# A change to a kernel

A Trainium2 kernel in Tile. Each change is traced through the code before it is run; then its result is given, and at the end why.

## The inputs

From the reference program:

~~~python
D_MODEL = 1024
BATCH = 1
SEQ = 1024
DEPTH = 1
DEC_BATCH = 1
DEC_SEQ = 256
PAST_LEN = 128
N_META = 16
ATTN_WIDTH = 512
HYENA_WIDTH = D_MODEL - ATTN_WIDTH
N_HEADS = 4
QK_NOPE = 128
QK_ROPE = 64
V_HEAD = ATTN_WIDTH // N_HEADS
Q_LORA = 256
KV_LORA = 128
ROPE_BASE = 10000.0
Q_BLOCK = 128
HYENA_ORDER = 2
SHORT_CONV = 3
FILTER_EMB = 33
FILTER_BANDS = (FILTER_EMB - 1) // 2
FILTER_HIDDEN = 64
N_FILTERS = HYENA_ORDER * 2 * HYENA_WIDTH
DECAY_TARGET = 1e-2
FAST_DECAY_PCT = 0.3
SLOW_DECAY_PCT = 1.5
D_FF = 4 * D_MODEL
NORM_EPS = 1e-6
IN_COLS = Q_LORA + KV_LORA + QK_ROPE + (HYENA_ORDER + 1) * HYENA_WIDTH
kernel_name = "hymba_mla_hyena_encoder"
~~~

The reference program's inputs, by name, type and shape:

~~~text
x_prompt: float32 [1, 1024, 1024]
x_sample: float32 [1, 256, 1024]
meta_tokens: float32 [16, 1024]
pre_mix_g: float32 [1, 1024]
w_in: float32 [1, 1024, 1984]
q_norm_g: float32 [1, 256]
w_uq: float32 [1, 256, 768]
kv_norm_g: float32 [1, 128]
w_ukv: float32 [1, 128, 1024]
conv_w: float32 [1, 3, 1536]
f_w1: float32 [1, 33, 64]
f_b1: float32 [1, 64]
f_freq: float32 [1, 64]
f_w2: float32 [1, 64, 64]
f_b2: float32 [1, 64]
f_w3: float32 [1, 64, 2048]
f_decay: float32 [1, 2048]
hy_bias: float32 [1, 2, 512]
attn_out_g: float32 [1, 512]
hy_out_g: float32 [1, 512]
w_o: float32 [1, 1024, 1024]
post_mix_g: float32 [1, 1024]
pre_mlp_g: float32 [1, 1024]
w_ff1: float32 [1, 1024, 4096]
w_ff2: float32 [1, 4096, 1024]
post_mlp_g: float32 [1, 1024]
~~~

## The kernel

This version passes the check below. Parts that the changes do not touch are left out, as marked.

~~~python
import math
from contextlib import ExitStack, contextmanager
from itertools import chain
import numpy as np
import concourse.bacc as bacc
import concourse.bass as bass
import concourse.tile as tile
from concourse import mybir
from concourse.bass_utils import run_bass_kernel_spmd
from concourse.masks import make_identity
F32 = mybir.dt.float32
F32R = mybir.dt.float32r
# ... lines 13 to 15 left out
PSUM = bass.MemoryType.PSUM
DRAM = bass.MemoryType.DRAM
P = 128
D = 1024
LP, LS, NM = 1024, 256, 16
T = LP + NM + LS
TM = LP + LS
TZ = T + NM
C_META, C_S = LP, LP + NM
NH, DN, DR, DV = 4, 128, 64, 128
FF = 4096
EPS = 1e-6
NFC = 1024 + 256 + 64
# ... lines 29 to 32 left out
    hi = b.view(np.float32)
    lo = (np.asarray(x, np.float64) - hi.astype(np.float64)).astype(np.float32)
# ... lines 35 to 54 left out
        for n, res, col in ((2048, t % 8, t % 8), (512, t % 2, 8 + t % 2)):
# ... lines 56 to 106 left out
    kr = w_in[:, 384:448]
# ... lines 108 to 143 left out
G_PRE, G_ATT, G_HY, G_PMIX, G_PMLP, G_POST, G_Q, G_KV = 0, 8, 12, 16, 24, 32, 40, 42
# ... lines 145 to 147 left out
def mk(ap, dims):
    return bass.AP(tensor=ap.tensor, offset=ap.offset, ap=[ap.ap[0]] + [list(d) for d in dims])
# ... lines 150 to 162 left out
def run(gen):
    for _ in gen:
        pass
def merge(*gens):
    run(weave(*gens))
# ... lines 168 to 186 left out
RING, NR, NV = 4, 8, 5
PINNED = (mybir.EngineType.PE, mybir.EngineType.Activation, mybir.EngineType.DVE)
class Builder:
# ... lines 190 to 195 stand in the diff
    def later(self, n):
        if self.dbg.get("pp"): print("PRIO", self.tc.cur_priority, n)
# ... lines 198 to 200 left out
    def pool(self, st, name, bufs=1, **kw):
        if kw.get("space") != DRAM:
            kw["reuse_waits"] = "tile"
        return st.enter_context(self.tc.tile_pool(name=name, bufs=bufs, **kw))
    def mm3(self, out, ah, al, bh, bl, start, stop):
        mm = self.nc.tensor.matmul
# ... lines 207 to 212 stand in the diff
        return (eng or self.nc.vector).tensor_tensor(out, src, f(hi), op=ALU.subtract).ins
    def tt(self, out, a, b, op, eng=None):
        (eng or self.nc.vector).tensor_tensor(out, a, b, op=op)
    def stt(self, out, x, s, y, op0, op1, eng=None):
        (eng or self.nc.vector).scalar_tensor_tensor(out, x, s, y, op0=op0, op1=op1)
    def split_g(self, hi, lo, x, g):
        self.nc.scalar.activation(hi, x, AF.Copy, scale=g)
        self.stt(lo, x, g, f(hi), ALU.mult, ALU.subtract)
    def squares(self, srcs, n, pool, tag, eng=None, bufs=3):
        acc = None
        for s in srcs:
            q = pool.tile([P, n], F32, name="sq", tag=tag, bufs=bufs)
            self.nc.scalar.activation(q, s, AF.Square)
            if acc is not None:
                self.tt(q, q, acc, ALU.add, eng)
            acc = q
        return acc
    def rstd(self, acc, dim, n, pool, pp, ptag, tag, out, step=512):
        nc = self.nc
        for c in range(0, n, step):
            w = min(step, n - c)
            ps = pp.tile([P, 512], F32, name="nps", tag=ptag)
            nc.tensor.matmul(ps[:, :w], lhsT=self.ones, rhs=acc[:, c:c + w], start=True, stop=True)
# ... lines 236 to 257 stand in the diff
        with ExitStack() as st:
            cp = self.pool(st, "const")
            dr = self.pool(st, "dram", space=DRAM)
            self.cp = cp
            self.ones = cp.tile([P, P], F32, name="ones")
            nc.vector.memset(self.ones, 1.0)
            self.ident = cp.tile([P, P], F32, name="ident")
            make_identity(nc, self.ident)
            self.eps = cp.tile([P, 1], F32, name="eps")
# ... lines 267 to 272 left out
            nc.gpsimd.memset(self.cb, 0.0)
            D_ = lambda s, n: dr.tile(s, F32, name=n)
# ... lines 275 to 281 stand in the diff
            self.d_oa = [D_([P, TM], f"oa{i}") for i in range(4)]
            self.d_oh = [D_([P, TM], f"oh{i}") for i in range(4)]
            self.d_mix = D_([P, 8, TM], "d_mix")
            self.d_h = D_([P, 8, TM], "d_h")
# ... lines 286 to 298 left out
    def g(self, i):
        return self.gains[:, i:i + 1]
    def phase_a(self):
        tc, nc, a = self.tc, self.nc, self.a
        with ExitStack() as st:
# ... lines 304 to 310 left out
            rs = ap_.tile([P, T], F32, name="rs")
            cw = self.cp.tile([P, 12, 3], F32, name="cw")
            nc.scalar.dma_start(cw, a["conv_w"])
            h2 = hp.tile([P, NFC], F32R, name="h2")
            load = lambda ti, pool, n: [self.ring(pool, a["w_in"][ti, :, q * 4:q * 4 + 4].rearrange("p a b -> p (a b)"), n) for q in range(2)]
            with ExitStack() as s2:
# ... lines 317 to 323 left out
                for k in range(8):
# ... lines 325 to 329 left out
                    for i in range(2):
                        for c in range(3):
                            cs = slice(c * 432, c * 432 + 432)
                            wh, wl = w[i][k // 4][0][:, k % 4], w[i][k // 4][1][:, k % 4]
                            last = self.mm3(out[i][c][:, :432], wh, wl, ah[k][:, cs], al[k][:, cs], k == 0, k == 7)
# ... lines 335 to 337 left out
                    q = sp.tile([P, T], F32, name="sqx", bufs=2)
                    nc.scalar.activation(q, x, AF.Square)
                    if k:
                        self.tt(q, q, acc, ALU.add)
# ... lines 342 to 348 stand in the diff
                        cs = slice(c * 432, c * 432 + 432)
                        self.tt(u[:, cs], out[i][c][:, :432], rs[:, cs], ALU.mult)
                    nc.sync.dma_start(self.d_cq[i][:, :LP], u[:, :LP])
                    nc.sync.dma_start(self.d_cq[i][:, LP:], u[:, C_S:])
                for _ in mlp:
                    pass
# ... lines 355 to 370 stand in the diff
    def take(self, gen, n):
        for i in range(n):
            yield next(gen)
    def filter_mlp(self, sp, ps, h2):
        nc, a = self.nc, self.a
        H = NFC // 2
# ... lines 377 to 384 left out
        src, w, b = feat, w1, vec[:, 0:1]
# ... lines 386 to 411 left out
        order = [14, 15] + list(range(12))
        for i, ti in enumerate(order):
# ... lines 414 to 417 left out
                pt = ps.tile([P, 512], F32, name="pp", tag="mm")
# ... lines 419 to 435 left out
    def conv(self, u, cw, ti, up, last):
# ... lines 437 to 452 left out
        add(C_S + 1, C_S + 128, 127, w0)
        add(C_S, C_S - 1, 1, w0)
        add(C_S, C_S + 128, 128, w2)
        add(C_S + 128, C_S + 1, 127, w2)
# ... lines 457 to 464 stand in the diff
        for i, r in enumerate(order):
            b0 = bank(r)
            b1 = bank(r + 4)
            s = bp.tile([P, 512], F32, name="bs", bufs=2)
            nc.scalar.copy(s, b1)
            p[r] = bp.tile([P, 512], F32, name="bpq", bufs=8)
            q[r] = bp.tile([P, 512], F32, name="bpq", bufs=8)
            self.tt(p[r], b0, s, ALU.add)
            self.tt(q[r], b0, s, ALU.subtract)
# ... lines 474 to 482 stand in the diff
        out = write(0)
        pm(out((0, 0), (1, 0)), out((0, 4), (1, 4)), v(e0), v(o0))
        pm(out((0, 2), (1, 6)), out((0, 6), (1, 2)), v(e1), rev(o1))
        yield 1.0
        tp, tm, u_p, um = l2(), l2(), l2(), l2()
        pm(v(tp), v(tm), v(q[0]), rev(q[2]))
        pm(v(u_p), v(um), v(q[1]), rev(q[3]))
        ca = bp.tile([P, 512], F32, name="bs", bufs=2)
        cc = bp.tile([P, 512], F32, name="bs", bufs=2)
        pm(v(ca), v(cc), v(u_p), rev(um))
        s = math.sqrt(0.5)
        out = write(1)
        self.stt(out((0, 1), (1, 7)), v(ca), s, v(tp), ALU.mult, ALU.add)
        self.stt(out((0, 5), (1, 3)), v(ca), -s, v(tp), ALU.mult, ALU.add)
        self.stt(out((1, 5), (0, 3)), v(cc), s, rev(tm), ALU.mult, ALU.add)
        self.stt(out((1, 1), (0, 7)), v(cc), -s, rev(tm), ALU.mult, ALU.add)
        yield 1.0
        write(2)
    def filters(self, st, h2):
        nc, a = self.nc, self.a
        fp = self.pool(st, "f_const", 1)
        tp = self.pool(st, "f_taps", 2)
        bp = self.pool(st, "f_bf", 1)
        ps = self.pool(st, "f_ps", 2, space=PSUM)
# ... lines 507 to 514 left out
        for oh in range(4):
# ... lines 516 to 525 left out
            bias = fp.tile([1, 256], F32, name="bias")
# ... lines 527 to 567 left out
            def bank(r):
                rho = (8 - r) % 8
                return spectrum(0, r, rho, fc(r), fc(rho), 1.0)
# ... lines 571 to 577 stand in the diff
                fl = t.rearrange("p c m n -> p (c m) n")
                def out(x, y):
                    i, j = (4 * z[0] + z[1] // 2 for z in (x, y))
                    return mk(fl[:, i], [[(j - i) * 256, 2], [1, 256]])
# ... lines 582 to 584 left out
            s = bp.tile([P, 512], F32, name="bs", bufs=2)
            nc.scalar.copy(s, b1)
            kt = bp.tile([P, 2, 2, 256], F32, name="kspec")
# ... lines 588 to 594 stand in the diff
            for i in range(4):
                n = slice(i * 64, i * 64 + 64)
                c = slice(i * 128, i * 128 + 128)
                nc.tensor.matmul(pt[:, n], lhsT=w3h[:, c], rhs=h2[:, 1280:1344], start=True, stop=False)
# ... lines 599 to 606 left out
            for cc in range(2):
                ct = 2 * h + cc
                self.tt(self.cf[:, o, ct, :, 15:31], tv[:, 0, cc, :, 0], tv[:, 1, cc, :, 1], ALU.add)
                if o == 0:
                    self.tt(self.cb[:, ct, :, 15:31], tv[:, 1, cc, :, 0], tv[:, 0, cc, :, 1], ALU.add)
            yield 1.0
    def prep(self, st, pp):
# ... lines 614 to 637 stand in the diff
        self.hi(urh, raw)
# ... lines 639 to 672 stand in the diff
                    for k in range(2):
                        w = slice(k * 256 + j * 128, k * 256 + j * 128 + 128)
                        self.mm3(pt[:, :n], urh[:, w], url[:, w], cqh[:, k, c:c + n], cql[:, k, c:c + n], k == 0, k == 1)
# ... lines 676 to 682 stand in the diff
                self.tt(qr[:, c0:c0 + n], qr[:, c0:c0 + n], cos[:, c1:c1 + n], ALU.mult, g2)
# ... lines 684 to 691 stand in the diff
        scale = (DN + DR) ** -0.5
        main = ((0, 512), (512, 512), (1024, 256))
        self.rest, self.sz_stack = ExitStack(), ExitStack()
        with ExitStack() as st:
            self.keep = ExitStack()
            self.kept = self.pool(self.keep, "b_head0")
            hps = [self.kept]
# ... lines 699 to 705 stand in the diff
            R = lambda s, n: cp.tile(s, F32R, name=n)
            (ckh, ckl), (cqh, cql), (ukh, ukl), (uqh, uql) = self.ckv, self.cq, self.uk, self.uq
            qst = [R([P, TM], f"qst{h}") for h in range(NH)]
            krh, krl = R([P, T], "krh"), R([64, T], "krl")
            stage = lambda n: pw.tile([P, n], F32, name="stage", tag="prob", bufs=3)
            def load_qst(h):
# ... lines 712 to 722 stand in the diff
                if banks[0] < 8 and banks[0] % 2:
                    return pv.tile([P, 512], F32, name="po")
                return pv.tile([P, 512], F32, name="pv")
            def head_prep(h, res):
                hp = hps[h % 2]
                kh = hp.tile([P, T], F32R, name="kh")
                kl = hp.tile([P, T], F32R, name="kl")
                w = slice(h * 128, h * 128 + 128)
                for c in range(0, T, 432):
                    pt = bank()
                    self.mm3(pt[:, :432], ukh[:, w], ukl[:, w], ckh[:, c:c + 432], ckl[:, c:c + 432], True, True)
                    self.hi(kh[:, c:c + 432], pt[:, :432])
                    self.lo(kl[:, c:c + 432], pt[:, :432], kh[:, c:c + 432])
                    yield 0.7
                qh = hp.tile([P, TM], F32R, name="qnh")
                ql = hp.tile([P, TM], F32R, name="qnl")
                res.extend((kh, kl, qh, ql))
                if h:
                    load_qst(h)
                for c, n in main:
                    pt = bank()
                    for k in range(2):
                        self.mm3(pt[:, :n], uqh[:, k, w], uql[:, k, w], cqh[:, k, c:c + n], cql[:, k, c:c + n], k == 0, k == 1)
                    nc.scalar.activation(qh[:, c:c + n], pt[:, :n], AF.Copy, scale=scale)
                    self.stt(ql[:, c:c + n], pt[:, :n], scale, f(qh[:, c:c + n]), ALU.mult, ALU.subtract)
                    yield 1.0
                vh = hp.tile([P, 11, P], F32R, name="vh")
                vl = hp.tile([P, 11, P], F32R, name="vl")
                res.extend((vh, vl))
                w = slice(512 + h * 128, 512 + h * 128 + 128)
                for blocks in ((0, 1, 2, 3), (4, 5, 6, 7), (8, 9), (10,)):
                    pt = bank()
                    for i, b in enumerate(blocks):
                        c = b * 128 if b < 8 else (C_S + (b - 8) * 128 if b < 10 else C_META)
                        n = 128 if b < 10 else 16
                        self.mm3(pt[:n, i * 128:i * 128 + 128], ckh[:, c:c + n], ckl[:, c:c + n], ukh[:, w], ukl[:, w], True, True)
                    b0, nb = blocks[0], len(blocks)
                    n = 128 if b0 < 10 else 16
                    src = pt[:n, :nb * 128].rearrange("p (b d) -> p b d", d=128)
                    self.hi(vh[:n, b0:b0 + nb], src)
                    self.lo(vl[:n, b0:b0 + nb], src, vh[:n, b0:b0 + nb])
                    yield 0.8
# ... lines 765 to 817 left out
            def weigh(h, t, qp, pth, ptl, rcs):
# ... lines 819 to 834 left out
                (nc.gpsimd if h >= self.dbg.get("oq", 4) else nc.sync).dma_start(self.d_oa[h][:, qp * 256:qp * 256 + 256], ot)
                yield
            heads = [[] for _ in range(NH)]
# ... lines 838 to 851 stand in the diff
                    if i.engine == self.rope_end.engine:
                        self.after(i, self.rope_end)
            for i in self.last_conv:
                for x in ins[n0:]:
# ... lines 856 to 862 left out
            for i in range(n + 3):
                start = len(nc.cur_bb.bb.instructions)
                sm = tn = nothing
                if i < n:
                    h, qt = units[i]
# ... lines 868 to 874 stand in the diff
                    self.low.close()
                    self.wr = self.pool(self.rest, "f_w", 4, side="right")
                    sz = self.pool(self.sz_stack, "sz", 1, side="right")
# ... lines 878 to 913 left out
        ins = self.nc.cur_bb.bb.instructions
# ... lines 915 to 918 left out
    def after(self, i, prev):
        self.tc.add_manual_dep(i, prev.name, mybir.DependencyInfo(mybir.DependencyClass.NoSync, mybir.DependencyReason.DATA), reason="order")
    def pin(self, start):
        ins = self.nc.cur_bb.bb.instructions
        for i in list(ins[start:]):
            if i.engine in PINNED and i.name not in self.free:
                prev = self.pinned.get(i.engine)
                if prev is not None:
                    self.tc.add_manual_dep(i, prev, mybir.DependencyInfo(mybir.DependencyClass.NoSync, mybir.DependencyReason.DATA), reason="order")
# ... lines 928 to 949 left out
    def sample_path(self, wr, pr):
        with ExitStack() as st:
            ap_ = self.pool(st, "s_a", side="right")
            ah, al = ap_.tile([P, 8, 256], F32R, name="a2h"), ap_.tile([P, 8, 256], F32R, name="a2l")
            rs2 = ap_.tile([P, 256], F32, name="rs2")
# ... lines 955 to 961 stand in the diff
        nc = self.nc
        two = lambda: tp.tile([P, 512], F32, name="osq", tag="two", bufs=2)
        acc = None
# ... lines 965 to 972 left out
        rs = tp.tile([P, n], F32, name="ors")
# ... lines 974 to 982 left out
    def mix(self, tp, np_, pp, ptag, ring, c, n, out, late, normed=None):
        nc, a = self.nc, self.a
        ah, al, rs2 = out
        G = 512 // n
        cx = c if c < LP else C_S
        hl = lambda: (np_.tile([P, 8, n], F32R, name=x) for x in ("onh", "onl"))
        if normed is not None:
            on = np_.tile([P, 4, n], F32, name="on0")
# ... lines 991 to 993 left out
            for i, x in enumerate((on, normed)):
                d = slice(4 * i, 4 * i + 4)
                self.hi(h[:, d], x)
# ... lines 997 to 1008 stand in the diff
        acc = None
        pts = {}
        for m, q in sorted(((m, q) for m in range(0, 8, G) for q in range(2)), key=lambda x: x[0] + 2 * G * x[1] - x[1]):
# ... lines 1012 to 1014 left out
            for i in range(G):
                wh, wl = ring(a["w_o"][m + i, :, q * 4:q * 4 + 4].rearrange("p a b -> p (a b)"))
# ... lines 1017 to 1027 left out
        pt = pp.tile([P, 512], F32, name="nps", tag=ptag)
        for i in range(G):
            nc.tensor.matmul(pt[:, :n], lhsT=self.ones, rhs=acc[:, i * n:i * n + n], start=i == 0, stop=i == G - 1)
        rs = tp.tile([P, n], F32, name="ors")
        v, w = (tp.tile([P, 512], F32, name="rv", tag="two", bufs=2)[:, :n] for _ in range(2))
        self.root(pt[:, :n], D, v, w, rs)
        yield 1.0
# ... lines 1035 to 1041 stand in the diff
            for i in range(m, m + G):
                self.split_g(ah[:, i], al[:, i], t[:, i], self.g(G_PMLP + i))
            sq = tp.tile([P, 512], F32, name="wsq", tag="two", bufs=2)
            nc.scalar.activation(sq, t[:, m:m + G].rearrange("p a b -> p (a b)"), AF.Square)
            if acc is not None:
# ... lines 1047 to 1053 stand in the diff
            nc.scalar.copy(rs2, acc)
        def later(tp, pp, ptag="mm", tag="two", nb=2):
            pn = pp.tile([P, 512], F32, name="nps", tag=ptag)
            nc.tensor.matmul(pn[:, :n], lhsT=self.ones, rhs=rs2, start=True, stop=True)
            v, w = (tp.tile([P, 512], F32, name="rv", tag=tag, bufs=nb)[:, :n] for _ in range(2))
            self.root(pn[:, :n], D, v, w, rs2)
        late.append(later)
    def first_half(self, st, out, late):
        pp = self.pool(st, "w_ps", 6, space=PSUM)
# ... lines 1063 to 1077 stand in the diff
                yield 2.0
    def mlp_sample(self, st, wr, pp, ah, al, rs2, late):
        nc, a = self.nc, self.a
        ap_ = self.pool(st, "sm_acc", side="right")
        sp = self.pool(st, "sm_s", 2, side="right")
        acc = ap_.tile([P, 8, 256], F32, name="acc")
# ... lines 1084 to 1121 left out
        cur = []
        yield from ff1(0, cur)
        for g in range(8):
            nxt = []
            if g < 7:
                yield from ff1(g + 1, nxt)
            yield from ff2(g, cur)
            cur = nxt
# ... lines 1130 to 1137 stand in the diff
        rs = xp.tile([P, 256], F32, name="sum", bufs=1)
        nc.sync.dma_start(rs, self.d_sum)
        with self.tc.issue_after(self.last_pe):
            nc.tensor.matmul(pt[:, :256], lhsT=self.ones, rhs=rs, start=True, stop=True)
# ... lines 1142 to 1144 left out
        for m in range(0, 8, 2):
            y, x = (xp.tile([P, 2, 256], F32, name=n) for n in ("y", "x"))
            nc.sync.dma_start(y, self.d_ys[:, m:m + 2])
            nc.sync.dma_start(x, self.d_h[:, m:m + 2, LP:])
# ... lines 1149 to 1155 stand in the diff
        self.mc = [self.kept.tile([96, 5, 2, P], F32R, name=f"mc{i}", tag=("kh", "kl")[i]) for i in range(2)]
        self.fc = [self.kept.tile([P, 4, 2, P], F32, name=f"fc{i}", tag=("qnh", "qnl")[i]) for i in range(2)]
# ... lines 1158 to 1166 left out
        for cc in range(n):
# ... lines 1168 to 1174 left out
        mm = self.nc.tensor.matmul
# ... lines 1176 to 1182 left out
        pr = bp.tile([P, 16, 16], F32, name="cpr", bufs=1)
        s1 = 1 if front else -1
        self.tt(pr, mk(end, [[0, 16], [1, 16]]), mk(coef[:, 15:16], [[s1, 16], [-s1, 16]]), ALU.mult, nc.gpsimd)
        cs = bp.tile([P, 16], F32, name="csum", bufs=2)
        nc.vector.tensor_reduce(cs, pr, axis=AX.X, op=ALU.add)
# ... lines 1188 to 1190 left out
    def hyena_sample(self, rope, sz, bank):
# ... lines 1192 to 1197 left out
        zs = sz.tile([P, 4, 272], F32, name="zs", bufs=2)
        for c in range(4):
            nc.sync.dma_start(zs[:, c], self.d_u[0][c][:, C_S:TZ])
        for o in range(2):
# ... lines 1202 to 1208 left out
            outs = sz.tile([P, 4, 272], F32, name="outs", tag="zs", bufs=2) if o == 0 else self.kept.tile([P, 4, 256], F32, name="os", tag="vl")
# ... lines 1210 to 1228 left out
            def product(h, xf):
                ks = rope.tile([P, 2, 2, 256], F32, name="ks", tag="qst0")
                nc.sync.dma_start(ks, self.d_ks[o][h])
                yield from self.product(xf, ks, temp)
# ... lines 1233 to 1242 left out
            def fold(c):
                tail = lambda t: mk(t[:, c, 120:121], [[1, 8], [128, 2]])
                self.folded(sz, self.cf[:, o, c, 1], ends[:, c, 0, 0:1], True, tail(outs), tail(xs))
                if o == 0:
# ... lines 1247 to 1253 stand in the diff
            for _ in forward(1, xf[1]):
                next(p, None)
                yield
            run(p)
# ... lines 1258 to 1267 left out
                on = sz.tile([P, 4, 256], F32, name="on", tag="zs", bufs=2)
# ... lines 1269 to 1271 left out
        self.o_sample = zs
# ... lines 1273 to 1280 left out
        ps = bank()
        nc.tensor.matmul(ps[:, :256], lhsT=self.ones, rhs=q[:, 0], start=True, stop=True)
        v = sz.tile([P, 2, 256], F32, name="rv", tag="zt", bufs=2)
        rs = sz.tile([P, 512], F32, name="rs", tag="bs")[:, :256]
# ... lines 1285 to 1288 left out
    def hyena(self, st):
# ... lines 1290 to 1292 left out
        sp = self.pool(st, "c_spec", 1)
        bp = self.pool(st, "c_bf", 1)
# ... lines 1295 to 1303 left out
        mm = nc.tensor.matmul
# ... lines 1305 to 1314 left out
        folded = lambda *x: self.folded(bp, *x)
        def forward(o, h, cnt, res):
            if o == 0:
# ... lines 1318 to 1324 stand in the diff
            nc.gpsimd.tensor_copy(ends[:, :, 0], zs[:, :, C_META:C_S])
            for cc in range(2):
                nc.gpsimd.tensor_copy(ends[:, cc, 1].rearrange("p (n r) -> p n r", r=8), mk(zs[:, cc, 126:127], [[1, 2], [128, 8]]))
# ... lines 1328 to 1330 left out
            cur = {}
            def bank(r):
# ... lines 1333 to 1335 left out
            def write(part):
                if "xf" not in cur:
                    cur["xf"] = sp.tile([P, 2, 8, 256], F32, name="xf")
                fl = cur["xf"].rearrange("p c m n -> p (c m) n")
                def out(x, y):
# ... lines 1341 to 1347 stand in the diff
            yield "half"
            for _ in rad:
                yield 4.5
            xf = cur["xf"]
            res.extend((ends, xf))
# ... lines 1353 to 1366 stand in the diff
            xv = xf.rearrange("p c (m e) n -> p c m (e n)", e=2)
            for odd in range(2):
                op = ALU.subtract if odd else ALU.add
                x, y, w0 = ([vt(), vt()] for _ in range(3))
# ... lines 1371 to 1397 left out
            for cc in range(2):
                ct = 2 * h + cc
                tail = lambda t: mk(t[:, cc, 126:127], [[1, 2], [128, 8]])
                folded(self.cf[:, o, ct, 0], ends[:, cc, 0, 0:1], True, tail(outs), tail(xs))
# ... lines 1402 to 1408 stand in the diff
            for v in gen:
                if v == "half":
# ... lines 1411 to 1418 left out
        for cnt in range(1, 5):
            gens = [(upto(prev[3]), 1.0)]
            if cnt < 4:
                res = []
                gen = forward(cnt // 2, cnt % 2, cnt, res)
                gens.append((upto(gen), 1.0))
            yield from weave(*gens)
            gens = [(inverse(*prev[:3]), 1.0)]
            if cnt < 4:
# ... lines 1428 to 1443 stand in the diff
        NG = 32 // GR
        SOLO = self.dbg.get("solo", 4)
        cp = self.pool(st, "f_acc0")
        sp = self.pool(st, "f_s0", 2)
# ... lines 1448 to 1450 left out
        acc, sps = [cp.tile([P, 8, 512], F32, name="acc0")], [sp]
# ... lines 1452 to 1455 left out
        def ff1(w1, ci, out, c=0, n=512):
# ... lines 1457 to 1477 left out
        def ff2(w2, ci, s, first, c=0, n=512, c0=0, tot=None):
# ... lines 1479 to 1500 left out
        def part(ci, c, n, tot=None):
# ... lines 1502 to 1505 left out
        def finish(ci, c, n, pt=None):
            rs = ep[0].tile([P, 512], F32, name="rs")[:, :n]
# ... lines 1508 to 1531 left out
            step = 2 if last else 4
            for m in range(8):
                x = xs[m // k][:, m % k]
                if m % 3 == 1:
                    nc.scalar.activation(av(m), av(m), AF.Copy, scale=self.g(G_POST + m))
                    self.tt(av(m), av(m), rs, ALU.mult, nc.gpsimd)
                    self.tt(av(m), av(m), x, ALU.add, nc.gpsimd)
                else:
# ... lines 1540 to 1546 stand in the diff
            yield from ff2(w2, ci, ss[ci], g == 0)
            ss[ci] = []
            yield from ff1(w1, ci, ss[ci])
        def alone(ci):
# ... lines 1551 to 1554 left out
        with ExitStack() as s2:
            half = self.second_half(s2, a2[1], late[1])
# ... lines 1557 to 1579 left out
def build(nc, arrays, dbg=None):
# ... lines 1581 to 1594 left out
    ys = np.empty((1, LS, D), np.float32)
    yp[0, _prompt_order()] = y[:LP]
    ys[0, _sample_order()] = y[LP:]
    return yp, ys
~~~

## The check

Each version is built for the chip and then run in the instruction-level simulator with its race detector on. The run must end, and the outputs must be finite and agree with the reference within bounds. A version can fail by a data race, a semaphore race, a deadlock, NaN or inf, wrong values, a read of memory that it has not written, or a refusal by the build. The simulator fills memory that was never written with NaN and refuses most reads of bytes that still belong to an earlier tile. Tile gives a tile its slot at its first write; tiles of one tag take their slots in the order in which the code first writes them, while other ready work may be reordered; a deadlock over slots is found when the kernel is built.

## Change 1, to the kernel above

~~~diff
--- before.py
+++ after.py
@@ -190,6 +190,7 @@
     def __init__(self, tc, a, dbg=None):
         self.tc, self.nc, self.a, self.dbg = tc, tc.nc, a, dbg or {}
         self.pinned, self.free = {}, set()
+        self.count = 0
     def hp(self, bit=0):
         return self.tc.high_priority() if self.dbg.get(f"hp{bit}", 1) else ExitStack()
     @contextmanager
@@ -207,6 +208,8 @@
         mm(out, lhsT=ah, rhs=bh, start=start, stop=False)
         mm(out, lhsT=ah, rhs=bl, start=False, stop=False)
         return mm(out, lhsT=al, rhs=bh, start=False, stop=stop).ins
+    def q(self, k):
+        return getattr(self.nc, {0: "sync", 1: "gpsimd", 2: "scalar"}[self.dbg.get("q_" + k, {"lz": 1}.get(k, 0))])
     def hi(self, out, src):
         return self.nc.scalar.copy(out, src).ins
     def lo(self, out, src, hi, eng=None):
@@ -236,22 +239,47 @@
             v = pool.tile([P, step], F32, name="rv", tag=tag, bufs=2)[:, :w]
             t = pool.tile([P, step], F32, name="rl", tag=tag, bufs=2)[:, :w]
             self.root(ps[:, :w], dim, v, t, out[:, c:c + w])
+    def rstd_t(self, accs, dim, n, w, pool, pp, ptag, pl=False):
+        nc = self.nc
+        nb, per = n // w, 512 // w
+        ps = pp.tile([P, 512], F32, name="nps", tag=ptag)
+        for b in range(nb):
+            for i, acc in enumerate(accs):
+                nc.tensor.matmul(ps[:w, b:b + 1], lhsT=acc[:, b * w:b * w + w], rhs=self.ones[:, 0:1], start=i == 0, stop=i == len(accs) - 1)
+        v, t, r = (pool.tile([P, nb], F32, name=x, bufs=1)[:w] for x in ("cv", "ct", "cr"))
+        if pl:
+            nc.scalar.activation(v, ps[:w, :nb], AF.Identity, bias=self.eps[:w], scale=1.0 / dim)
+            nc.scalar.activation(r, v, AF.Abs_reciprocal_sqrt)
+            self.tt(t, r, r, ALU.mult, nc.gpsimd)
+            self.tt(t, t, v, ALU.mult, nc.gpsimd)
+            nc.gpsimd.tensor_scalar(t, t, -0.5, 1.5, op0=ALU.mult, op1=ALU.add)
+            self.tt(r, t, r, ALU.mult, nc.gpsimd)
+        else:
+            self.root(ps[:w, :nb], dim, v, t, r)
+        for c in range(0, nb, per):
+            m = min(per, nb - c)
+            pt = pp.tile([P, 512], F32, name="nps", tag=ptag)
+            for b in range(m):
+                nc.tensor.transpose(pt[:, b * w:b * w + w], mk(r[:, c + b:c + b + 1], [[0, P]]), self.ident[:w, :w])
+            yield slice(c * w, (c + m) * w), pt[:, :m * w]
     def root(self, ps, dim, v, t, r):
         nc = self.nc
-        nc.scalar.activation(v, ps, AF.Identity, bias=self.eps, scale=1.0 / dim)
+        nc.scalar.activation(v, ps, AF.Identity, bias=self.eps[:ps.shape[0]], scale=1.0 / dim)
         nc.scalar.activation(r, v, AF.Abs_reciprocal_sqrt)
         nc.scalar.activation(t, r, AF.Square)
         self.stt(t, t, -0.5, v, ALU.mult, ALU.mult)
         self.stt(r, t, 1.5, r, ALU.add, ALU.mult)
-    def ring(self, pool, src, bufs, rp=None):
+    def ring(self, pool, src, bufs, rp=None, every=0):
         nc = self.nc
+        self.count += 1
+        eng = nc.vector if every and self.count % every == 0 else nc.gpsimd
         raw = (rp or pool).tile([P, 512], F32, name="w_raw")
         v = raw.rearrange("p (a b) -> p a b", a=4)
-        nc.sync.dma_start(v if len(src.shape) == 3 else raw, src)
+        self.last_load = nc.sync.dma_start(v if len(src.shape) == 3 else raw, src).ins
         wh = pool.tile([P, 4, P], F32R, name="w_hi", bufs=bufs)
         wl = pool.tile([P, 4, P], F32R, name="w_lo", bufs=bufs)
         self.hi(wh, v)
-        self.lo(wl, v, wh, nc.gpsimd)
+        self.lo(wl, v, wh, eng)
         return wh, wl
     def build(self):
         tc, nc, a = self.tc, self.nc, self.a
@@ -275,7 +303,6 @@
             self.d_u = [[D_([P, TZ], f"u{g}{c}") for c in range(4)] for g in range(3)]
             self.d_cq = [D_([P, TM], f"cq{i}") for i in range(2)]
             self.d_ck = D_([P, T], "ck")
-            self.d_kr = D_([64, T], "kr")
             self.d_qr = [D_([P, TM], f"qr{i}") for i in range(2)]
             self.d_k = [[D_([P, 2, 8, 256], f"k{o}{h}") for h in range(2)] for o in range(2)]
             self.d_ks = [[D_([P, 2, 2, 256], f"ks{o}{h}") for h in range(2)] for o in range(2)]
@@ -342,7 +369,8 @@
                     acc = q
                 w = load(14, wp, 3)
                 with tc.issue_after(last), self.hp(5):
-                    self.rstd(acc, D, T, sp, pn, "mm", "rt", rs, 432)
+                    for cs, x in self.rstd_t([acc], D, T, 108, sp, pn, "mm"):
+                        nc.scalar.copy(rs[:, cs], x)
                 for i in range(2):
                     u = up.tile([P, T], F32, name="u")
                     for c in range(3):
@@ -355,16 +383,17 @@
             ps = self.pool(st, "a_ps", 3, space=PSUM)
             fin = self.in_proj(ah, al, rs, cw, lambda ti: load(ti, wp, 3), w, up, ps)
             with ExitStack() as s2:
-                merge((self.take(fin, self.dbg.get("tk", 33)), 1.0), (self.filters(s2, h2), 1.0))
+                merge((self.take(fin, self.dbg.get("tk", 34)), 1.0), (self.filters(s2, h2), 1.0))
             sh.close()
             self.low = ExitStack()
             rp = self.pool(self.low, "b_low", side="right")
             R = lambda s, n: rp.tile(s, F32R, name=n)
             self.ckv, self.cq = (R([P, T], "ckh"), R([P, T], "ckl")), (R([P, 2, TM], "cqh"), R([P, 2, TM], "cql"))
             self.uk, self.uq = (R([P, 1024], "ukh"), R([P, 1024], "ukl")), (R([P, 2, 512], "uqh"), R([P, 2, 512], "uql"))
+            self.ropes = ExitStack()
             with ExitStack() as s2:
                 pp = self.pool(s2, "p_ps", 4, space=PSUM)
-                merge((fin, 1.0), (self.prep(s2, pp), 1.0))
+                merge((fin, 1.0), (self.prep(self.ropes, pp), 1.0))
             n = len(self.nc.cur_bb.bb.instructions)
             self.conv(*self.last_conv)
             self.last_conv = list(self.nc.cur_bb.bb.instructions)[n:]
@@ -457,8 +486,8 @@
         add(T + 1, C_META, 15, w0)
         add(T, C_META + 1, 15, w2)
         add(TZ - 1, C_S, 1, w2)
-        (nc.gpsimd if last and self.dbg.get("cg", 1) else nc.sync).dma_start(self.d_u[ti // 4][ti % 4], z)
-    def radix8(self, bank, bp, write, order=(0, 2, 1, 3)):
+        (nc.gpsimd if ti >= self.dbg.get("ug", 11) else nc.sync).dma_start(self.d_u[ti // 4][ti % 4], z)
+    def radix8(self, bank, bp, write, order=(0, 2, 1, 3), kind="f"):
         nc = self.nc
         p, q = {}, {}
         v = lambda t: t.rearrange("p (c n) -> p c n", c=2)
@@ -474,9 +503,12 @@
             yield 1.0
         l2 = lambda: bp.tile([P, 512], F32, name="bl", bufs=4)
         rev = lambda t: v(t)[:, ::-1, :]
+        pool = self.dbg.get("ro" + kind, ())
+        ct = [0]
         def pm(out_p, out_m, x, y):
-            self.tt(out_p, x, y, ALU.add)
-            self.tt(out_m, x, y, ALU.subtract)
+            for o, op in ((out_p, ALU.add), (out_m, ALU.subtract)):
+                self.tt(o, x, y, op, self.nc.gpsimd if ct[0] in pool else None)
+                ct[0] += 1
         e0, e1, o0, o1 = l2(), l2(), l2(), l2()
         pm(e0, e1, p[0], p[2])
         pm(o0, o1, p[1], p[3])
@@ -571,7 +603,7 @@
             cur = {}
             def write(part):
                 if part:
-                    nc.sync.dma_start(self.d_k[o][h].rearrange("p c (m e) n -> p c m e n", e=2)[:, :, :, part - 1], cur["t"])
+                    self.q("k").dma_start(self.d_k[o][h].rearrange("p c (m e) n -> p c m e n", e=2)[:, :, :, part - 1], cur["t"])
                 if part == 2:
                     return None
                 t = cur["t"] = bp.tile([P, 2, 4, 256], F32, name="spec")
@@ -588,7 +620,7 @@
             v = lambda t: t.rearrange("p (c n) -> p c n", c=2)
             self.tt(kt[:, :, 0], v(b0), v(s), ALU.add)
             self.tt(kt[:, :, 1], v(b0), v(s), ALU.subtract)
-            nc.sync.dma_start(self.d_ks[o][h], kt)
+            self.q("ks").dma_start(self.d_ks[o][h], kt)
             yield 1.0
             yield from self.radix8(bank, bp, write)
             pt = ps.tile([P, 512], F32, name="tps")
@@ -614,24 +646,26 @@
         nc, a = self.nc, self.a
         g1 = nc.gpsimd if self.dbg.get('g1', 0) else None
         main = ((0, 512), (512, 512), (1024, 256))
-        tp = self.pool(st, "p_tmp", 1)
-        W = lambda n, name: tp.tile([P, n], F32, name=name, tag="wide", bufs=4)
+        tp = self.pool(st, "p_tmp", 1, side="right")
+        W = lambda n, name, i: tp.tile([P, n], F32, name=name, tag=f"wide{i}")
         H = lambda n, name: tp.tile([P, n], F32, name=name, tag="half", bufs=2)
         after = lambda: self.tc.issue_after(self.last_pe)
         (ckh, ckl), (cqh, cql), (ukh, ukl), (uqh, uql) = self.ckv, self.cq, self.uk, self.uq
-        uk = W(1024, "ukr")
+        uk = W(1024, "ukr", 0)
         nc.sync.dma_start(uk, a["w_ukv"])
-        uq = W(1024, "uqr").rearrange("p (a b) -> p a b", a=2)
+        uq = W(1024, "uqr", 1).rearrange("p (a b) -> p a b", a=2)
         nc.sync.dma_start(uq, a["w_uq"][:, :, :512])
         for h, l, x in ((ukh, ukl, uk), (uqh, uql, uq)):
             self.hi(h, x)
             self.lo(l, x, h, nc.gpsimd)
-        cq = [W(TM, "cq") for k in range(2)]
+        cq = [W(TM, "cq", 2 + k) for k in range(2)]
         for k in range(2):
             nc.sync.dma_start(cq[k], self.d_cq[k])
-        rs, ck = W(TM, "rsq"), W(T, "ck")
+        ck = W(T, "ck", 0)
         nc.sync.dma_start(ck, self.d_ck)
-        acc = self.squares(cq, TM, tp, "half", bufs=2)
+        acc = [H(TM, "sq") for k in range(2)]
+        for k in range(2):
+            nc.scalar.activation(acc[k], cq[k], AF.Square)
         raw = tp.tile([P, 512], F32, name="uqr", tag="rt", bufs=2)
         nc.sync.dma_start(raw.rearrange("p (a b) -> p a b", a=2), a["w_uq"][:, :, 512:768])
         urh, url = (tp.tile([P, 512], F32R, name=n) for n in ("urh", "url"))
@@ -639,34 +673,35 @@
         self.lo(url, raw, urh, nc.gpsimd)
         yield 1.0
         with after():
-            self.rstd(acc, 256, TM, tp, pp, "mm", "rt", rs)
+            for cs, x in self.rstd_t(acc, 256, TM, 128, tp, pp, "mm", self.dbg.get("pl", 0)):
+                for k in range(2):
+                    self.stt(cq[k][:, cs], cq[k][:, cs], self.g(G_Q + k), x, ALU.mult, ALU.mult)
         for k in range(2):
-            self.stt(cq[k], cq[k], self.g(G_Q + k), rs, ALU.mult, ALU.mult)
             self.hi(cqh[:, k], cq[k])
             self.lo(cql[:, k], cq[k], cqh[:, k], nc.gpsimd if self.dbg.get('e1', (0, 1))[k] else None)
         yield 1.0
         cos, sin = H(T, "cos"), H(T, "sin")
         nc.sync.dma_start(cos, a["c_cos"])
         nc.sync.dma_start(sin, a["c_sin"])
-        acc = self.squares([ck], T, tp, "wide", bufs=4)
+        sq = W(T, "sq", 1)
+        nc.scalar.activation(sq, ck, AF.Square)
         yield 1.0
-        rs = W(T, "rsk")
         with after():
-            self.rstd(acc, 128, T, tp, pp, "mm", "rt", rs)
-        self.stt(ck, ck, self.g(G_KV), rs, ALU.mult, ALU.mult)
+            for cs, x in self.rstd_t([sq], 128, T, 108, tp, pp, "mm", self.dbg.get("pl", 0)):
+                self.stt(ck[:, cs], ck[:, cs], self.g(G_KV), x, ALU.mult, ALU.mult)
         self.hi(ckh, ck)
         self.lo(ckl, ck, ckh, nc.gpsimd if self.dbg.get('e2', 0) else None)
         yield 1.0
-        ka, kb = W(T, "ka"), W(T, "kb")
+        ka, kb = W(T, "ka", 2), W(T, "kb", 0)
         nc.sync.dma_start(ka[0:64], self.d_u[2][3][0:64, :T])
         nc.sync.dma_start(kb[0:64], self.d_u[2][3][64:128, :T])
         self.tt(ka[0:64], ka[0:64], cos[0:64], ALU.mult, g1)
         self.tt(kb[0:64], kb[0:64], sin[0:64], ALU.mult, g1)
         self.tt(ka[0:64], ka[0:64], kb[0:64], ALU.add, g1)
-        nc.sync.dma_start(self.d_kr, ka[0:64])
+        self.ka = ka
         yield 1.0
         for j in range(2):
-            qr, qs = W(TM, "qr"), W(TM, "qs")
+            qr, qs = W(TM, "qr", 1 if j else 3), W(TM, "qs", 0)
             for c, n in main:
                 pt = pp.tile([P, 512], F32, name="qps", tag="mm")
                 with after():
@@ -676,7 +711,7 @@
                 nc.scalar.activation(qr[:, c:c + n], pt[:, :n], AF.Copy, scale=(DN + DR) ** -0.5)
             for q4 in range(4):
                 d = (q4 ^ 1) * 32
-                nc.sync.dma_start(qs[d:d + 32], qr[q4 * 32:q4 * 32 + 32])
+                self.q("qs").dma_start(qs[d:d + 32], qr[q4 * 32:q4 * 32 + 32])
             yield 1.0
             g2 = nc.gpsimd if self.dbg.get('g2', (0, 1))[j] else None
             for c0, c1, n in ((0, 0, LP), (LP, C_S, LS)):
@@ -684,8 +719,9 @@
                 self.tt(qs[:, c0:c0 + n], qs[:, c0:c0 + n], sin[:, c1:c1 + n], ALU.mult, g2)
             self.tt(qr, qr, qs, ALU.add, nc.gpsimd if j or self.dbg.get('e3', 0) else None)
             if j == 0:
+                self.qr = qr
                 self.rope_end = list(nc.cur_bb.bb.instructions)[-1]
-            nc.sync.dma_start(self.d_qr[j], qr)
+            self.q("qr").dma_start(self.d_qr[j], qr)
             yield 1.0
     def phase_b(self):
         tc, nc, a = self.tc, self.nc, self.a
@@ -699,7 +735,6 @@
             cp = self.pool(st, "b_rope")
             pw = self.pool(st, "b_prob", 4)
             wk = self.pool(st, "b_work", 2)
-            hps.append(self.pool(st, "b_head1"))
             pset = self.pool(st, "b_set", 1, space=PSUM)
             sets = [pset.tile([P, 1536], F32, name=f"sset{i}") for i in range(2)]
             pv = self.pool(st, "b_pv", 1, space=PSUM)
@@ -712,11 +747,8 @@
                 raw = stage(TM)
                 for i in range(2):
                     nc.sync.dma_start(raw[i * 64:i * 64 + 64], self.d_qr[h // 2][(h % 2) * 64:(h % 2) * 64 + 64])
-                if h:
-                    nc.gpsimd.tensor_copy(qst[h], raw)
-                else:
-                    self.hi(qst[h], raw)
-                self.lo(qst[h][64:128], raw[64:128], qst[h][64:128], nc.gpsimd if h else None)
+                nc.gpsimd.tensor_copy(qst[h], raw)
+                self.lo(qst[h][64:128], raw[64:128], qst[h][64:128], nc.gpsimd)
             banks = [0]
             def bank():
                 banks[0] += 1
@@ -838,14 +870,21 @@
             prep = head_prep(0, heads[0])
             n0 = len(nc.cur_bb.bb.instructions)
             with self.hp(4):
-                load_qst(0)
-                raw = stage(T)
-                for i in range(2):
-                    nc.sync.dma_start(raw[i * 64:i * 64 + 64], self.d_kr)
-                self.hi(krh, raw)
-                self.lo(krl, raw[0:64], krh[0:64])
-                for _ in range(6):
-                    next(prep)
+                self.hi(krh[0:64], self.ka[0:64])
+                self.lo(krl, self.ka[0:64], krh[0:64])
+                nc.sync.dma_start(krh[64:128], krh[0:64])
+                raw = stage(TM)
+                nc.sync.dma_start(raw[64:128], self.qr[0:64])
+                self.hi(qst[0][0:64], self.qr[0:64])
+                self.hi(qst[0][64:128], raw[64:128])
+                self.lo(qst[0][64:128], raw[64:128], qst[0][64:128])
+                self.ropes.close()
+                hps.append(self.pool(st, "b_head1"))
+                for _ in range(self.dbg.get("n6", 6)):
+                    next(prep, None)
+            early = head_prep(1, heads[1])
+            for _ in range(self.dbg.get("ne", 0)):
+                next(early)
             ins = list(nc.cur_bb.bb.instructions)
             if self.dbg.get("rd", 1):
                 for i in ins[n0:]:
@@ -868,7 +907,7 @@
                     if i % 10 == 2 and h + 1 < NH:
                         for _ in prep:
                             pass
-                        prep = head_prep(h + 1, heads[h + 1])
+                        prep = head_prep(h + 1, heads[h + 1]) if h else early
                     prob[i] = []
                     sm = softmax(heads[h], h, qt * 128, qt < 8, sets[qt % 2], reads[qt % 2], prob[i])
                 if i == 33:
@@ -955,7 +994,7 @@
             late = []
             with ExitStack() as s2:
                 tp = self.pool(s2, "s_t", 1, side="right")
-                yield from self.mix(tp, tp, pr, "mm", lambda s: self.ring(wr, s, RING), LP, 256, (ah, al, rs2), late, self.o_sample)
+                yield from self.mix(tp, tp, pr, "mm", lambda s: self.ring(wr, s, RING, None, self.dbg.get("m0", 0)), LP, 256, (ah, al, rs2), late, self.o_sample)
             yield "ready"
             yield from self.mlp_sample(st, wr, pr, ah, al, rs2, late[0])
     def normed(self, tp, pp, ptag, on, gi, n, oh, ol):
@@ -997,12 +1036,9 @@
                 self.lo(l[:, d], x, h[:, d])
         else:
             h, l = hl()
-            on = []
-            for i, src in enumerate((self.d_oa, self.d_oh)):
-                t = np_.tile([P, 4, n], F32, name=f"on{i}")
-                for k in range(4):
-                    nc.sync.dma_start(t[:, k], src[k][:, c:c + n])
-                on.append(t)
+            on = [np_.tile([P, 4, n], F32, name=f"on{i}") for i in range(2)]
+            for j in range(8):
+                nc.sync.dma_start(on[j // 4][:, j % 4], (self.d_oa, self.d_oh)[j // 4][j % 4][:, c:c + n])
             for i in range(2):
                 yield from self.normed(tp, pp, ptag, on[i], (G_ATT, G_HY)[i], n, h[:, 4 * i:4 * i + 4], l[:, 4 * i:4 * i + 4])
         t = tp.tile([P, 8, n], F32, name="mx")
@@ -1035,7 +1071,7 @@
         acc = None
         for m in range(0, 8, G):
             x = tp.tile([P, G, n], F32, name="wx", bufs=1 if n == 256 else 2)
-            nc.sync.dma_start(x, a["x_t"][m:m + G, :, cx:cx + n].rearrange("k p n -> p k n"))
+            self.q("x").dma_start(x, a["x_t"][m:m + G, :, cx:cx + n].rearrange("k p n -> p k n"))
             for i in range(m, m + G):
                 self.stt(t[:, i], t[:, i], self.g(G_PMIX + i), rs, ALU.mult, ALU.mult)
             self.tt(t[:, m:m + G], t[:, m:m + G], x, ALU.add)
@@ -1047,7 +1083,7 @@
                 self.tt(sq, sq, acc, ALU.add)
             acc = sq
             yield self.dbg.get("y4", 1.5)
-        nc.sync.dma_start(self.d_h[:, :, c:c + n], t)
+        self.q("dh").dma_start(self.d_h[:, :, c:c + n], t)
         if G == 2:
             self.tt(rs2, acc[:, :256], acc[:, 256:], ALU.add)
         else:
@@ -1063,15 +1099,15 @@
         tp = self.pool(st, "w_t", 1)
         wr = self.pool(st, "w_w", 3)
         np_ = self.pool(st, "w_n", 1)
-        yield from self.mix(tp, np_, pp, "mm", lambda s: self.ring(wr, s, 3), 0, 512, out, late)
+        yield from self.mix(tp, np_, pp, "mm", lambda s: self.ring(wr, s, 3, None, self.dbg.get("m1", 0)), 0, 512, out, late)
     def second_half(self, st, out, late):
-        wr = self.pool(st, "w2_w", 2)
+        wr = self.pool(st, "w2_w", self.dbg.get("wb", 4))
         tp = self.pool(st, "w2_t", 1)
         pp = self.pool(st, "w2_ps", 2, space=PSUM)
         h, l, r = out
         for i in range(2):
             d = slice(i * 256, i * 256 + 256)
-            yield from self.mix(tp, tp, pp, "mm", lambda s: self.ring(wr, s, 3), 512 + 256 * i, 256, (h[:, :, d], l[:, :, d], r[:, d]), late)
+            yield from self.mix(tp, tp, pp, "mm", lambda s: self.ring(wr, s, self.dbg.get("wn", 3), None, self.dbg.get("m2", 1)), 512 + 256 * i, 256, (h[:, :, d], l[:, :, d], r[:, d]), late)
             if i == 0:
                 yield 3.0
                 late.pop()(tp, pp)
@@ -1130,8 +1166,8 @@
         flat = lambda m: acc[:, m:m + 2].rearrange("p a b -> p (a b)")
         q = self.squares([flat(m) for m in range(0, 8, 2)], 512, sp, "r", None, 2)
         self.tt(q[:, :256], q[:, :256], q[:, 256:], ALU.add)
-        nc.sync.dma_start(self.d_sum, q[:, :256])
-        nc.sync.dma_start(self.d_ys, acc)
+        self.q("sum").dma_start(self.d_sum, q[:, :256])
+        self.q("ys").dma_start(self.d_ys, acc)
     def finish_sample(self, tp, pp, xp):
         nc, a = self.nc, self.a
         pt = pp.tile([P, 512], F32, name="p1")
@@ -1149,7 +1185,7 @@
             for i in range(2):
                 self.stt(y[:, i], y[:, i], self.g(G_POST + m + i), rs, ALU.mult, ALU.mult)
             self.tt(y, y, x, ALU.add)
-            nc.sync.dma_start(a["y"][:, m:m + 2, LP:], y)
+            self.q("y2").dma_start(a["y"][:, m:m + 2, LP:], y)
             yield 5.0
     def conv_constants(self):
         nc, a = self.nc, self.a
@@ -1247,7 +1283,7 @@
                     self.folded(sz, self.cb[:, c, 1], ends[:, c, 1, 0:1], False, outs[:, c, 256:272], xs[:, c, 256:272])
             if o:
                 yield from self.norm_sample(sz, on, G_ATT, bank)
-                nc.sync.dma_start(self.d_na, on)
+                self.q("na").dma_start(self.d_na, on)
             xf = [sz.tile([P, 2, 2, 256], F32, name="xf", bufs=2) for _ in range(2)]
             yield from forward(0, xf[0])
             p = product(0, xf[0])
@@ -1318,7 +1354,7 @@
                 zs = zp.tile([P, 2, C_S], F32, name="zs", tag="zz", bufs=2)
                 for cc in range(2):
                     with ExitStack() if cnt else self.hp(7):
-                        nc.sync.dma_start(zs[:, cc], self.d_u[0][2 * h + cc][:, :C_S])
+                        self.q("lz").dma_start(zs[:, cc], self.d_u[0][2 * h + cc][:, :C_S])
             else:
                 zs = z1[h]
             ends = zp.tile([P, 2, 2, 16], F32, name="ends", bufs=2)
@@ -1341,7 +1377,7 @@
                     i, j = (8 * z[0] + z[1] for z in (x, y))
                     return mk(fl[:, i], [[(j - i) * 256, 2], [1, 256]])
                 return out
-            rad = self.radix8(bank, bp, write)
+            rad = self.radix8(bank, bp, write, kind="c")
             for _ in range(4):
                 next(rad)
                 yield 1.7
@@ -1353,14 +1389,14 @@
             yield "half"
             for mq in (0, 2, 1, 3):
                 t = sp.tile([P, 2, 2, 256], F32, name="kt", bufs=2)
-                nc.sync.dma_start(t, self.d_k[o][h][:, :, mq * 2:mq * 2 + 2])
-                run(self.product(xf[:, :, mq * 2:mq * 2 + 2], t, [bp.tile([P, 2, 256], F32, name="bl", bufs=4) for _ in range(4)]))
+                self.q("lk").dma_start(t, self.d_k[o][h][:, :, mq * 2:mq * 2 + 2])
+                run(self.product(xf[:, :, mq * 2:mq * 2 + 2], t, [bp.tile([P, 2, 256], F32, name="bl", bufs=4) for _ in range(4)], self.dbg.get("pc", (0,))))
                 yield 3.6
         def inverse(o, h, res):
             ends, xf = res
             xs = zp.tile([P, 2, C_S], F32, name="xg")
             for cc in range(2):
-                nc.sync.dma_start(xs[:, cc], self.d_u[1 + o][2 * h + cc][:, :C_S])
+                self.q("lx").dma_start(xs[:, cc], self.d_u[1 + o][2 * h + cc][:, :C_S])
             width = 260 if o == 0 else 256
             outs = zp.tile([P, 2, C_S], F32, name="outs", tag="zz", bufs=2)
             vt = lambda: self.bv.tile([P, 512], F32, name="bv")
@@ -1402,7 +1438,7 @@
                 if o == 0:
                     folded(self.cb[:, ct, 0], ends[:, cc, 1, 0:1], False, outs[:, cc, C_META:C_S], xs[:, cc, C_META:C_S])
                 else:
-                    nc.sync.dma_start(self.d_oh[ct][:, :LP], outs[:, cc, :LP])
+                    self.q("oh").dma_start(self.d_oh[ct][:, :LP], outs[:, cc, :LP])
             z1[h] = outs
             yield 2.0
         def upto(gen):
@@ -1428,16 +1464,17 @@
                 gens.append((upto(gen), 1.0))
                 prev = (cnt // 2, cnt % 2, res, gen)
             yield from weave(*gens)
-    def product(self, x, k, t):
+    def product(self, x, k, t, pool=()):
         xr, xi, kr, ki = x[:, 0], x[:, 1], k[:, 0], k[:, 1]
-        self.tt(t[0], xr, kr, ALU.mult)
-        self.tt(t[1], xi, ki, ALU.mult)
+        tt = lambda i, *x: self.tt(*x, self.nc.gpsimd if i in pool else None)
+        tt(0, t[0], xr, kr, ALU.mult)
+        tt(1, t[1], xi, ki, ALU.mult)
         yield
-        self.tt(t[2], xr, ki, ALU.mult)
-        self.tt(t[3], xi, kr, ALU.mult)
+        tt(2, t[2], xr, ki, ALU.mult)
+        tt(3, t[3], xi, kr, ALU.mult)
         yield
-        self.tt(xr, t[0], t[1], ALU.subtract)
-        self.tt(xi, t[2], t[3], ALU.add)
+        tt(4, xr, t[0], t[1], ALU.subtract)
+        tt(5, xi, t[2], t[3], ALU.add)
     def mlp(self, st, wr, a2, first, late):
         tc, nc, a = self.tc, self.nc, self.a
         GR = 2
@@ -1540,7 +1577,7 @@
                     self.stt(av(m), av(m), self.g(G_POST + m), rs, ALU.mult, ALU.mult)
                     self.tt(av(m), av(m), x, ALU.add)
                 if m % step == step - 1:
-                    nc.sync.dma_start(a["y"][:, m - step + 1:m + 1, col:col + n], acc[ci][:, m - step + 1:m + 1, c:c + n])
+                    self.q("y").dma_start(a["y"][:, m - step + 1:m + 1, col:col + n], acc[ci][:, m - step + 1:m + 1, c:c + n])
                 yield 1.0
         ss, start, ep = [[], []], [True, True], []
         def step(ci, g, w2, w1):
~~~

### Trace

1. The hunks in order:
- `__init__`: a counter `self.count`. `q(k)`: returns a DMA queue, sync by default, gpsimd for "lz".
- `rstd_t`: a transposed root-mean-square, with PSUM tiles `nps`, tags cv/ct/cr, ones and ident. `root`: slices `eps`. `ring`: an `every` option for the engine of `lo`.
- `d_kr` is dropped. Phase A uses `rstd_t` with width 108. `take` goes from 33 to 34, and `self.ropes` now holds prep's pool. The conv store chooses its queue by `ti`.
- `radix8` and `product`: optional gpsimd operations.
- `prep`: pool on the right side, tags wide0 to wide3, `self.ka` and `self.qr` kept.
- `phase_b`: b_head1 opens later; `krh`, `krl` and `qst[0]` are built from `ka` and `qr`; `early` appears.
- `mix`, `second_half` (4 buffers) and several stores through `q`.

2. `rstd_t` in phase A. T=1296, w=108, so nb=12 and per=4. For b=0 the matmul takes `acc[:, 0:108]` as lhsT and `ones[:, 0:1]` as rhs, so the output is [108,1]; b=11 takes 1188:1296. Does each `start` hurt earlier columns? The Trainium skill's PSUM page says that `first_mm` clears bits over the bank, not data, and every earlier column is already complete. With two accumulators, both matmuls of column b come before column b+1 starts. No sum is lost.

3. The transposes. `mk(r[:, c + b:c + b + 1], [[0, P]])` is [108,128] with step 0 in the free dimension, which reads each value 128 times. With `ident[:108,:108]` the output is [128,108] at column b*108, so four fill 432 of 512 fp32 columns of one bank. Partition i of block b holds element b*108+i, which is the column order of `acc`. Slices are 0:432, 432:864 and 864:1296. In prep, TM=1280 and w=128 give nb=10 with m=4,4,2, so the slices end at 1280. Coverage is whole.

4. `root` on [108,12]: `eps[:108]`, v, t and r all have 108 partitions. The only PSUM operand is the activation's input. The consumers `stt(cq..., x)` take one PSUM tensor input, which VectorE may do. `pl` is 0, so no gpsimd branch runs. This closes.

5. The tags in prep, each with one buffer:
- wide0: ukr, ck, kb, qs, qs.
- wide1: uqr, sq, qr of j=1.
- wide2: cq0, ka.
- wide3: cq1, qr of j=0.

Could `self.ka` or `self.qr` be overwritten before phase B? Nothing follows ka in wide2 or qr of j=0 in wide3, so both survive until `self.ropes.close()`. The "half" tag has two buffers: two squares, then cos and sin; the squares' last readers are the column matmuls, printed before cos. No slot cycle appears.

6. Pool nesting. p_tmp is opened on the right after b_low and closed before `self.low.close()`. b_head1 opens on the left after b_work, its former place among the SBUF pools. p_tmp takes 4*5184 + 2*5184 + 2*2048 + 2*2048 = 39,296 bytes plus the small cv/ct/cr, and stands beside the left pools until b_head1 (31,872 bytes) opens. The total depends on omitted lines and cannot be formed.

7. `take(..., 34)`: if `fin` ended before 34 yields, `next` would raise. Its yields are in omitted lines 414 to 435, so that is not decided here. The `ti >= 11` store: ti=11 is the last in `order`, so one conv goes to gpsimd. It writes `d_u[2][3]`, which `ka` and `kb` read earlier in trace order; Tile tracks that write after read.

8. `phase_b`, new block. `krh` comes from `R`, hence F32R, [128,1296]. `self.hi(krh[0:64], self.ka[0:64])` is a ScalarE copy from F32 that writes F32R, as elsewhere. `lo` reads `f(hi)` and writes `krl` [64,1296], legal shapes. Then comes
`nc.sync.dma_start(krh[64:128], krh[0:64])`.
The data dependency on `hi` is tracked. Is the operand pair legal on this queue? Source and destination are both F32R views; neither is passed through `f(...)`.

9. The Trainium skill's DMA page states that a float32r source is read as float32, so a float32r destination always casts, that a cast during DMA is possible only on the GpSimd queue, and that this split is enforced at build time. Here the destination dtype is F32R and the issuing engine is sync, an HWDGE queue. Source dtype taken as float32 and destination float32r therefore differ, and the transfer counts as a cast on a queue that has none.

10. Is that line reached on the default path? It sits under `with self.hp(4)`, straight after `n0`, with no `dbg` condition. The removed code moved `d_kr` into the F32 `stage` tile, 64 rows at a time, and only then made F32R with `self.hi(krh, raw)`; no DMA had an F32R destination there. The other new DMA, `raw[64:128]` from `self.qr[0:64]`, is F32 to F32 and is fine on sync. So the `krh` copy alone meets the rule.

11. `qst[0]`: `hi` writes 0:64 from `qr` and 64:128 from `raw`, then `lo` rewrites 64:128 as raw minus hi. That is the former content. `raw[0:64]` is never written and never read. For h>0 `load_qst` uses gpsimd copies on SBUF, legal. `early` is advanced 0 times by default and becomes `prep` when h is 0 at i=2, so head 1 is prepared once.

12. `product` with `pool=(0,)`: operation 0 runs on gpsimd with `xr`, `kr` and `t[0]`, all SBUF tiles, so no PSUM operand reaches it. `hyena_sample` calls it without `pool`. `radix8` looks up "rof" or "roc", both empty by default, so every `pm` operation stays on VectorE.

13. `ring` in `second_half`: `every=1` makes `self.count % 1 == 0` always true, so `lo` runs on VectorE: SBUF to SBUF, matching shapes. w_raw has four buffers instead of two, 4,096 bytes more; w_hi and w_lo keep three. The loads in `mix` fill `on[0]` for j=0..3 and `on[1]` for j=4..7, as before. `q("lz")` moves an F32 load to gpsimd, legal.

14. Weighing: the arithmetic of `rstd_t`, the tag rotation and the kept tiles hold. The one finding is the sync DMA with an F32R destination, which is met on every schedule while the kernel is being built, before any race or value could be seen. The remaining doubt is whether the builder exempts a copy whose two sides are both float32r; the stated rule gives no such exemption. The forecast is that the build refuses the kernel.

Verdict before the run: the build refuses it (chance of passing: 30 in 100).

### Result

The version was refused by the build.

~~~text
ValueError: only gpsimd can initiate dmas that cast (dtypes that differ, or float32r to float32r), but attempted to cast in_=AP(tensor=Tile(name='krh_3788', shape=VecI64([128, 1296]), dtype=dt.float32r, base_partition=0, manual_sbuf_range=None, manual_base_name=None, donated_from=None), offset=0, ap=[[1296, 64], [1, 1296]], const_val=None, runtime_checks=(), dep_tracking_offset=None) to out=AP(tensor=Tile(name='krh_3788', shape=VecI64([128, 1296]), dtype=dt.float32r, base_partition=0, manual_sbuf_range=None, manual_base_name=None, donated_from=None), offset=82944, ap=[[1296, 64], [1, 1296]], const_val=None, runtime_checks=(), dep_tracking_offset=None)
  line 1628, in kernel: build(nc, arrays)
  line 1624, in build: Builder(tc, a, dbg).build()
  line 320, in build: self.phase_b()
  line 875, in phase_b: nc.sync.dma_start(krh[64:128], krh[0:64])
~~~

## Trying a fix

Steps 8 to 10 found this fault. The message names `krh_3788` as both in_ and out, float32r, 64 rows of 1296; offset 82944 is 64 * 1296, hence `krh[64:128]`. The repair must issue this copy from gpsimd, keeping the SBUF route that replaced `d_kr`.

~~~diff
--- before.py
+++ after.py
@@ -873,5 +873,5 @@
                 self.hi(krh[0:64], self.ka[0:64])
                 self.lo(krl, self.ka[0:64], krh[0:64])
-                nc.sync.dma_start(krh[64:128], krh[0:64])
+                nc.gpsimd.dma_start(krh[64:128], krh[0:64])
                 raw = stage(TM)
                 nc.sync.dma_start(raw[64:128], self.qr[0:64])
~~~

The message allows gpsimd a float32r to float32r transfer, and the values are already rounded, so the second half should equal the first. Tile orders the DMA after `hi` and before readers of `krh[64:128]`. No tile is added, so no space total moves. The other printed new DMAs carry F32. What remains is a fault hidden behind this refusal: the count of 34 yields already held, but the later `b_head1`, the kept rope pool and slot order are not yet shown to work. Chance of passing: 70 in 100.

The patched version passed the check.

The run confirms that the build accepts the copy from gpsimd and that the outputs agree with the reference; nothing was run on a chip. The patch cures the fault for the check, adds no order and keeps the route that replaced `d_kr`. "The repair must issue this copy from gpsimd" is too strong: moving `self.ka[0:64]` by sync into a float32 `stage` tile and rounding with `self.hi` also avoids the cast.

## Why change 1 failed

The Trainium skill's DMA page gives the rule: a float32r source is read as float32, so a float32r destination always casts, and only the GpSimd queue casts.

The replaced code moved the float32 `d_kr` into a float32 `stage` tile and rounded afterwards with `self.hi(krh, raw)`, so neither of its DMAs wrote F32R.

On a chip. The build refuses this version, so no program exists and nothing reaches a chip.

The trace in hindsight. The forecast was right. Steps 8 to 10 decided it. The result settles the doubt of step 14, whether two float32r sides are exempt: the message lists that pair as a cast.

Step 6 is false in "4*5184" and in the total of 39,296 bytes: wide3 holds only cq1 and qr of j=0, both of TM = 1,280 float32, so it takes 5,120 bytes, and the sum is 3*5184 + 5120 + 2*5184 + 2*2048 + 2*2048 = 39,232. The forecast does not rest on it.

Step 7 left open whether `fin` yields 34 times, since its yields are in left-out lines; the build got past `take` with 34 and reached `phase_b`, so it did not end early there. The space total that step 6 could not form fits too, since the patched version, which adds no tile, passed.

To carry over. When a change adds a DMA or moves one to another queue, check both dtypes and the queue: dtypes that differ count as a cast, and so does a float32r destination, float32r to float32r included, and only gpsimd may start a DMA that casts.
